# A change to a kernel

A Trainium2 kernel in raw Bass. Each change is traced through the code before it is run; then its result is given, and at the end why.

## The inputs

From the reference program:

~~~python
D_MODEL = 1024
BATCH = 1
SEQ = 512
DEPTH = 2
GRID_W = 64
CTX_LEN = 256
EPS = 1e-6
ROPE_BASE = 10000.0
HEAD_DIM = 64
SWA_HEADS = 6
SWA_KV_HEADS = 2
SWA_WINDOW = 128
SWA_BLOCK = 128
GDN_HEADS = 6
GDN_DK = 64
GDN_DV = 64
GDN_CONV = 5
GDN_CHUNK = 64
MLA_HEADS = 4
MLA_Q_RANK = 192
MLA_KV_RANK = 128
MLA_NOPE = 64
MLA_ROPE = 32
MLA_V = 64
MLA_BLOCK = 128
D_MIX = SWA_HEADS * HEAD_DIM + GDN_HEADS * GDN_DV + MLA_HEADS * MLA_V
GDN_QKV = 2 * GDN_HEADS * GDN_DK + GDN_HEADS * GDN_DV
PROJ_SPLITS = (SWA_HEADS * HEAD_DIM, SWA_KV_HEADS * HEAD_DIM, SWA_KV_HEADS * HEAD_DIM,
               GDN_QKV, GDN_HEADS * GDN_DV, 4 * GDN_HEADS,
               MLA_Q_RANK, MLA_KV_RANK, MLA_ROPE)
D_PROJ = sum(PROJ_SPLITS)
N_EXPERTS = 64
MOE_TOP_K = 8
MOE_GROUPS = 8
MOE_TOPK_GROUPS = 4
D_EXPERT = 256
D_SHARED = 256
ROUTED_SCALE = 2.5
MOE_BLOCK = 128
kernel_name = "hybrid_dit_hymba_swa_gdn_mla_moe"
~~~

The reference program's inputs, by name, type and shape:

~~~text
x: float32 [1, 512, 1024]
c: float32 [1, 1024]
ctx: float32 [1, 256, 1024]
c_ctx: float32 [1024]
ada_w: float32 [2, 1024, 6144]
ada_b: float32 [2, 6144]
mix_norm_pre: float32 [2, 1024]
mix_norm_post: float32 [2, 1024]
ffn_norm_pre: float32 [2, 1024]
ffn_norm_post: float32 [2, 1024]
w_in: float32 [2, 1024, 2552]
w_out: float32 [2, 1024, 1024]
swa_sink: float32 [2, 6]
gdn_conv_w: float32 [2, 5, 1152]
gdn_a_log: float32 [2, 2, 6]
gdn_dt_bias: float32 [2, 2, 6]
gdn_norm_w: float32 [2, 64]
mla_q_norm: float32 [2, 192]
mla_w_uq: float32 [2, 192, 384]
mla_kv_norm: float32 [2, 128]
mla_w_ukv: float32 [2, 128, 512]
router_w: float32 [2, 1024, 64]
router_bias: float32 [2, 64]
expert_w_gate: float32 [2, 64, 1024, 256]
expert_w_up: float32 [2, 64, 1024, 256]
expert_w_down: float32 [2, 64, 256, 1024]
shared_w_gate: float32 [2, 1024, 256]
shared_w_up: float32 [2, 1024, 256]
shared_w_down: float32 [2, 256, 1024]
~~~

## The kernel

This version passes the check below. Parts that the changes do not touch are left out, as marked.

~~~python
import numpy as np
import concourse.bass as bass
from concourse import mybir
from contextlib import ExitStack
F32 = mybir.dt.float32
I32 = mybir.dt.int32
ACT = mybir.ActivationFunctionType
ALU = mybir.AluOpType
AX = mybir.AxisListType
P = 128
D = 1024
DK = D // P
# ... lines 13 to 15 left out
NTOK = NT * P
EPS = 1e-6
GRID_W = 64
SWA_H, SWA_KV, HD = 6, 2, 64
GH = 6
MH, MNOPE, MROPE = 4, 64, 32
MQ = MNOPE + MROPE
QR, KVR = 192, 128
O_K = SWA_H * HD
# ... lines 25 to 37 left out
CHUNK = 64
NLEV = 6
NE, TOPK, DE = 64, 8, 256
NGRP, GSZ, TOPG = 8, 8, 4
# ... lines 42 to 45 left out
def shape_constants():
    parts, at = {}, {}
    i = np.arange(P)
    same = (i[:, None] // CHUNK) == (i[None, :] // CHUNK)
# ... lines 50 to 68 left out
    def rope(dim):
        half = dim // 2
# ... lines 71 to 89 left out
        at[k] = (n, n + v.shape[1])
# ... lines 91 to 97 left out
    at, n = {}, 0
    for k, w in COLS + ROWS:
        at[k] = (n, n + w)
# ... lines 101 to 151 left out
def build(nc, A, out):
    C_AT = shape_constants()[1]
    S_AT, NSMALL = small_layout()
    NCONST = max(b for _, b in C_AT.values())
    dram = lambda name, shape, dt=F32: nc.dram_tensor(name, shape, dt).ap()
# ... lines 157 to 159 left out
    cat_dram = dram("cat", (NTOK, D))
# ... lines 161 to 163 left out
    with outer:
        arena = Arena(outer.enter_context(nc.sbuf_tensor("arena", [P, ARENA_WORDS], F32)), ARENA_WORDS)
        sbuf = arena.take
        psum = outer.enter_context(nc.psum_tensor("psum", [P, 8, 512], F32))
# ... lines 168 to 172 left out
        def cst(name, a=0, b=None):
            lo, hi = C_AT[name]
            return const[:, lo + a:(lo + b if b is not None else hi)]
        def par(l, name, a=0, b=None):
            lo, hi = S_AT[name]
# ... lines 178 to 194 left out
        def phase_modulation():
            NB = 4
            st, S = ExitStack(), Sems(nc, "mod")
            with st:
# ... lines 199 to 205 left out
                with nc.Block() as block:
# ... lines 207 to 215 left out
                    def _(act):
                        act.wait_ge(cond_in, 16)
                        nc.scalar.activation(sc[:, :, :], cc[:, :, :], ACT.Silu).then_inc(silu_done, 1)
                        for b in range(NB):
                            act.wait_ge(prod, b + 1)
                            nc.scalar.copy(row[:, b], psum[:, b, :]).then_inc(row_ready, 1)
# ... lines 222 to 249 left out
        def make_rows(l, tag, kinds, rows):
            st, S = ExitStack(), Sems(nc, f"rows{tag}{l}")
            n_items = 2 * len(kinds)
            with st:
# ... lines 254 to 256 left out
                with nc.Block() as block:
                    @block.vector
                    def _(dve):
# ... lines 260 to 270 left out
                        for n in range(n_items):
                            if n >= 2:
                                dve.wait_ge(bcast, n - 1)
                            nc.vector.tensor_tensor(
                                diag[:, n % 2].rearrange("p (k c) -> p k c", c=P),
                                cst("ident").unsqueeze(1).to_broadcast([P, DK, P]),
                                col[:, n // 2, n % 2].unsqueeze(2).to_broadcast([P, DK, P]), ALU.mult).then_inc(diag_ready, 1)
# ... lines 278 to 306 left out
        def phase_front(l, nq, vb, featroom, lateroom):
# ... lines 308 to 322 left out
            with st:
# ... lines 324 to 351 left out
                prod, out_done, set_up, astep = S("prod"), S("out_done"), S("set_up"), S("astep")
# ... lines 353 to 362 left out
                with nc.Block() as block:
                    @block.sync
                    def _(sp):
# ... lines 366 to 380 left out
                        if l == 0:
                            for b in range(FULL, NBMAX, 8):
                                sp.dma_start(y_dram[b * P:(b + 8) * P, :].rearrange("(b p) d -> p b d", p=P),
                                             const[:, 0:D].unsqueeze(1).to_broadcast([P, 8, D])).then_inc(filled, 16)
# ... lines 385 to 409 left out
                    def _(act):
# ... lines 411 to 415 left out
                        def evict_chan(j, s):
# ... lines 417 to 420 left out
                            nc.scalar.copy(chan[:, j, a:a + w], bank(n, w)).then_inc(out_done, 1)
# ... lines 422 to 426 left out
                        def take_feat(j):
# ... lines 428 to 430 left out
                            nc.scalar.copy(feat[:, :, j * P:(j + 1) * P], flat.rearrange("p (i n) -> p i n", n=P)).then_inc(feat_ready, 1)
                        def evict_tok(i, c):
# ... lines 433 to 435 left out
                            if c == 0:
# ... lines 437 to 441 left out
                                nc.scalar.copy(p_[:, O_CKV:W_PATT], ps[:, W_VB + SWA_KV * HD:]).then_inc(out_done, 1)
                            elif c == 1:
# ... lines 444 to 446 left out
                                nc.scalar.activation(z_[:, 0:Z_A], ps[:, O_K:], ACT.Silu).then_inc(out_done, 1)
                            else:
                                nc.scalar.activation(z_[:, Z_A:], ps[:, 0:GH * HD - Z_A], ACT.Silu).then_inc(z_ready, 1)
                                nc.scalar.copy(p_[:, O_CQ:O_CKV], ps[:, GH * HD - Z_A:]).then_inc(out_done, 1)
# ... lines 451 to 454 left out
                        def take_unit(i):
# ... lines 456 to 459 left out
                            nc.scalar.copy(gkT[:, :, i * P:(i + 1) * P], flat[:, 384:768].rearrange("p (m n) -> p m n", n=P)).then_inc(u_out, 1)
                        def square_latent(i):
                            if i:
                                act.wait_ge(up_done, i)
                            act.wait_ge(out_done, number["tok", i, 2 if asked(i) else 0] + 1)
# ... lines 465 to 468 left out
                        def take_latent(i):
# ... lines 470 to 477 left out
                            nc.scalar.copy(skT[:, sl], psum[:, 0, 3 * P:4 * P]).then_inc(copied1, 1)
                        def take_heads(i):
# ... lines 480 to 483 left out
                            nc.scalar.copy(mkT[0:MQ, :, sl], psum[0:MQ, 1, :].rearrange("p (m n) -> p m n", n=P)).then_inc(copied2, 1)
# ... lines 485 to 529 left out
                    def _(dve):
# ... lines 531 to 559 left out
                        for j in range(NGT):
                            dve.wait_ge(out_done, 2 * j + 2)
# ... lines 562 to 577 left out
                        for i in range(NT):
# ... lines 579 to 581 left out
                            nc.vector.tensor_tensor(v, v, nrm[:, i].unsqueeze(2).to_broadcast([P, 12, HD]), ALU.mult).then_inc(unit_done, 1)
# ... lines 583 to 593 left out
                        for i in range(NT):
                            p_ = patt[:, i % 2]
                            lo = 0 if asked(i) else O_K
# ... lines 597 to 634 left out
                            nc.vector.tensor_copy(km[:, :, MNOPE:MQ], kr[:, :].unsqueeze(1).to_broadcast([P, MH, MROPE])).then_inc(qk_done, 1)
                            dve.wait_ge(qk_done, i + 1)
                    @block.tensor
                    def _(pe):
                        def item(it):
                            kind, a, b = it
                            n = number[it]
                            if n >= 4:
                                pe.wait_ge(out_done, n - 3)
# ... lines 644 to 688 left out
                        def up(i):
# ... lines 690 to 694 left out
                            if asked(i):
                                nc.tensor.matmul(psum[:, 2, 0:MH * MQ], cT[:, 0:P], wuq[:, 0, :], start=True, stop=False)
                                nc.tensor.matmul(psum[:, 2, 0:MH * MQ], cT[0:QR - P, P:2 * P], wuq[0:QR - P, 1, :], start=False, stop=True)
                            nc.tensor.matmul(psum[:, 3, :], cT[:, 2 * P:3 * P], wukv[:, :], start=True, stop=True).then_inc(up_done, 1)
                        def turn_heads(i):
                            pe.wait_ge(qk_done, i + 1)
                            for h in range(MH):
# ... lines 702 to 746 left out
        def phase_attention(l, nq, vb, sqT, skT, mqT, mkT, mv, cat):
            units = []
            for h in range(SWA_H + MH):
                for i in range(nq):
                    swa = h < SWA_H
# ... lines 752 to 758 left out
            NU = len(units)
            blocks = [(0, b) for b in range(4, 12)] + [(1, b) for b in range(4)] if l == 0 else [(1, b) for b in range(4, 12)]
            EVERY = NU // len(blocks)
            OUT, MOD = 6, 7
            st, S = ExitStack(), Sems(nc, f"at{l}")
            with st:
# ... lines 765 to 776 left out
                cat_out = S("cat_out")
                step, scored, nb_done, exp_done, turned, et_done, pv_done, out_done = (
                    S("step"), S("scored"), S("nb_done"), S("exp_done"), S("turned"), S("et_done"), S("pv_done"), S("out_done"))
                sflat = lambda u: psum[:, 2 * (u % 2):2 * (u % 2) + 2, :].rearrange("p b n -> p (b n)")
                span = lambda un: (512 - P * len(un[3]), 512 + CTXN)
                tflat = psum[:, 4:6, :].rearrange("p b n -> p (b n)")
                with nc.Block() as block:
                    @block.sync
                    def _(sp):
                        for n, (ml, b) in enumerate(blocks):
# ... lines 787 to 796 stand in the diff
                            h, i, swa, local, keys = units[u]
                            if u >= 2:
                                pe.wait_ge(exp_done, u - 1)
                            if swa:
                                g, j = h // 3, h % 3
                                q, k = sqT[:, j, i * P:(i + 1) * P], kz[:, g]
                            else:
                                q, k = mqT[0:MQ, h - SWA_H, i * P:(i + 1) * P], mkT[0:MQ, h - SWA_H, :]
# ... lines 805 to 814 left out
                        def values(u):
                            h, i, swa, local, keys = units[u]
                            pe.wait_ge(et_done, u + 1)
                            if u:
                                pe.wait_ge(out_done, u)
                            for c, kt in enumerate(keys):
                                v = vb[:, kt, (h // 3) * HD:(h // 3 + 1) * HD] if swa else mv[:, kt, h - SWA_H, :]
# ... lines 822 to 836 left out
                        for u in range(NU):
                            n, at = u // EVERY, u % EVERY
                            if u + 1 < NU:
# ... lines 840 to 847 left out
                        values(NU - 1)
                    @block.vector
                    def _(dve):
# ... lines 851 to 876 left out
                        def write(u):
                            h, i = units[u][0:2]
                            c = h * HD if h < SWA_H else (SWA_H + GH + h - SWA_H) * HD
                            dve.wait_ge(pv_done, u + 1)
                            nc.vector.tensor_scalar(cat[:, i, c:c + HD], psum[:, OUT, (u % 2) * HD:(u % 2 + 1) * HD], den[:, u % 4:u % 4 + 1], None,
                                                    ALU.mult).then_inc(out_done, 1)
                            dve.wait_ge(out_done, u + 1)
# ... lines 884 to 886 left out
                        for u in range(NU):
# ... lines 888 to 896 left out
                        if NU >= 2:
                            write(NU - 2)
                        norm(NU - 1)
                        write(NU - 1)
                    @block.scalar
                    def _(act):
# ... lines 903 to 914 left out
                        for g in range(SWA_KV):
                            nc.scalar.copy(kz[64 * g:64 * g + 64, g], skT[64 * g:64 * g + 64, :]).then_inc(kz_ready, 1)
                        for u in range(min(2, NU)):
                            exps(u)
                        for u in range(NU):
# ... lines 920 to 923 left out
                            nc.scalar.copy(ET[:, u % 2, 0:n], tflat[:, 0:n]).then_inc(et_done, 1)
                            m = u // EVERY
                            if m < len(blocks) and u % EVERY == 1:
# ... lines 927 to 929 left out
                                nc.scalar.copy(row[:, :], psum[:, MOD, :]).then_inc(row_ready, 1)
                            if u + 2 < NU:
                                exps(u + 2)
                S.end()
        def phase_gdn_prepare(l, vb, feat, gqT, gkT, U, WT, QT, IT, KO, gS):
            st, S = ExitStack(), Sems(nc, f"gp{l}")
            H2 = 2 * GH
            B0 = SWA_KV * HD
            GW = GH * CHUNK
            LAST = NLEV - 1
# ... lines 940 to 945 stand in the diff
                g = sbuf(st, "g", [P, NT, H2])
                na = sbuf(st, "na", [P, H2])
                gc = sbuf(st, "gc", [P, NT, H2])
                nb = sbuf(st, "nbg", [P, NT, H2])
                eg = sbuf(st, "eg", [P, NT, H2])
                ek = sbuf(st, "ek", [P, NT, H2])
                step, astep, g_ready, sums, gc_ready, eg_ready = (
                    S("step"), S("astep"), S("g_ready"), S("sums"), S("gc_ready"), S("eg_ready"))
# ... lines 954 to 959 stand in the diff
                    [S(f"{name}{c}") for c in range(4)] for name in ("x_prod", "x_done", "dt_prod", "dt_done", "tr_done", "d_done")]
                half = lambda r: slice(64 * r, 64 * r + 64)
                chain = lambda G, d: 2 * (G % 2) + d
                nth = lambda G, v: LAST * (G // 2) + v
                blk = lambda q, m: slice((3 * q + m) * CHUNK, (3 * q + m + 1) * CHUNK)
                v6 = lambda ap: ap.rearrange("p (b n) -> p b n", n=CHUNK)
                b6 = lambda ap: ap.unsqueeze(1).to_broadcast([P, GH, CHUNK])
# ... lines 967 to 972 stand in the diff
                        live = [(G, a + 1)] if G < NT else []
                        if G and a < 2:
                            live.append((G - 1, a + 4))
                        slots.append((G, a, live))
                with nc.Block() as block:
                    @block.scalar
                    def _(act):
# ... lines 980 to 992 left out
                        def gates(H):
                            for d in range(2):
                                act.wait_ge(rowed, 2 * H + d + 1)
                                nc.scalar.activation(KO[:, H, d], psum[:, d, 0:GW], ACT.Exp).then_inc(exp_done, 1)
                        def take_q(H):
                            for d in range(2):
                                act.wait_ge(q_turned, 2 * H + d + 1)
                                nc.scalar.copy(QT[:, H, d], psum[:, d, 0:GW]).then_inc(q_copied, 1)
                        def take_inverse(G, v):
                            for d in range(2):
                                c = chain(G, d)
                                act.wait_ge(tr_done[c], nth(G, v) + 1)
                                nc.scalar.copy(U[:, G, d], psum[:, 4 + c, 0:GW]).then_inc(d_done[c], 1)
                        def tail(G):
                            for d in range(2):
                                act.wait_ge(u_prod, 2 * G + d + 1)
                                nc.scalar.copy(U[:, G, d], psum[:, 4 + chain(G, d), 0:GW]).then_inc(u_copied, 1)
                            act.wait_ge(wt_prod, 2 * G + 2)
# ... lines 1011 to 1016 stand in the diff
                        for G, a, live in slots:
                            if a == 0 and G + 1 < NT:
# ... lines 1019 to 1024 stand in the diff
                                    take_inverse(T, v)
                            if a == 2 and G + 1 < NT:
                                take_inverse(G + 1, 0)
                    @block.gpsimd
                    def _(pool):
                        def scaled(out_, src, sc, i, d):
                            return nc.gpsimd.tensor_tensor(out_.rearrange("p (h e) -> p h e", e=HD), src.rearrange("p (h e) -> p h e", e=HD),
                                                           sc[:, i, d * GH:(d + 1) * GH].unsqueeze(2).to_broadcast([P, GH, HD]), ALU.mult)
                        def per_head(t, i, d):
                            return t[:, i, d * GH:(d + 1) * GH].rearrange("p (m q) -> p q m", q=2).unsqueeze(3).to_broadcast([P, 2, 3, CHUNK])
                        qmn = lambda ap: ap.rearrange("p (q m n) -> p q m n", q=2, m=3)
                        wide = lambda ap: ap.unsqueeze(1).unsqueeze(1).to_broadcast([P, 2, 3, CHUNK])
                        def exponents(H):
                            for d in range(2):
                                nc.gpsimd.tensor_tensor(qmn(KO[:, H, d]), wide(cst("reach", d * CHUNK, (d + 1) * CHUNK)),
                                                        per_head(g, H, d), ALU.mult).then_inc(trig_done, 1)
                                nc.gpsimd.tensor_tensor(qmn(U[:, H, d]), wide(cst("beyond", d * CHUNK, (d + 1) * CHUNK)),
# ... lines 1042 to 1044 left out
                                scaled(QT[:, H, d], feat[:, H, 0:GH * HD], eg, H, d).then_inc(qe_done, 1)
                        def first_level(H):
                            for d in range(2):
                                n = 2 * H + d
                                pool.wait_ge(lt_done, n + 1)
# ... lines 1050 to 1057 stand in the diff
                                n = 2 * H + d
                                if H >= 2:
                                    pool.wait_ge(wt_prod, n - 3)
                                scaled(kg[:, H % 2, d], feat[:, H, GH * HD:2 * GH * HD], eg, H, d).then_inc(kg_done, 1)
                                pool.wait_ge(it_done, n + 1)
# ... lines 1063 to 1075 left out
                    def _(pe):
# ... lines 1077 to 1082 left out
                        for r in range(2):
                            last = nc.tensor.matmul(psum[:, 2 + r, 0:NT * H2], cst("half", r * P, (r + 1) * P), gv, start=True, stop=True)
# ... lines 1085 to 1087 left out
                        def gate_rows(H):
                            for d in range(2):
# ... lines 1090 to 1092 left out
                                nc.tensor.matmul(psum[:, d, 0:GW], cst("chunk"), KO[:, H, d], start=True, stop=False)
                                nc.tensor.matmul(psum[:, d, 0:GW], cst("ident"), U[:, H, d], start=False, stop=True).then_inc(rowed, 1)
                        def products(H):
# ... lines 1096 to 1099 left out
                            for f, other in ((0, gkT), (1, gqT)):
                                for m in range(3):
                                    for q in range(2):
                                        for r in range(2):
                                            sl = slice(H * P + 64 * r, H * P + 64 * r + 64)
                                            last = nc.tensor.matmul(psum[half(r), 2 + q, (3 * f + m) * CHUNK:(3 * f + m + 1) * CHUNK],
                                                                    gkT[half(q), m, sl], other[half(q), m, sl], start=True, stop=True)
                            last.then_inc(kk_done, 1)
                        def turn_q(H):
                            for d in range(2):
                                n = 2 * H + d
                                pe.wait_ge(qe_done, n + 1)
                                pe.wait_ge(exp_done, n + 1)
                                for k in range(3):
                                    last = nc.tensor.transpose(psum[:, d, k * P:(k + 1) * P], QT[:, H, d, k * P:(k + 1) * P], cst("ident"))
# ... lines 1115 to 1127 stand in the diff
                                pe.wait_ge(x_done[c], nth(G, v - 1) + 1)
                                for m, q in heads:
                                    for r in range(2):
                                        b = blk(q, m)
                                        last = nc.tensor.matmul(psum[half(r), 4 + c, b], X[half(r), c, b], DT[half(r), G % 3, d, b], start=True, stop=True)
# ... lines 1133 to 1159 stand in the diff
                                for m, q in heads:
# ... lines 1161 to 1167 stand in the diff
                        turn_q(0)
                        turn_inverse(0, 0)
                        for G, a, live in slots:
# ... lines 1171 to 1176 stand in the diff
                                products(G + 1)
                            if a == 2 and G:
                                solve(G - 1)
                            for T, v in live:
                                correct(T, v)
                            if front:
                                turn_q(G + 1)
                            for T, v in live:
                                if v < LAST:
# ... lines 1186 to 1189 left out
                    def _(dve):
                        ch = Chain(dve, step)
                        ch(nc.vector.tensor_scalar(sp_[:, :, 0:H2], vb[:, :, B0:B0 + H2], -1.0, None, ALU.mult))
                        ch(nc.vector.tensor_tensor(sp_[:, :, H2:2 * H2], vb[:, :, B0 + H2:B0 + 2 * H2],
                                                   par(l, "dt_bias").unsqueeze(1).to_broadcast([P, NT, H2]), ALU.add))
                        dve.wait_ge(astep, 4)
                        ch(nc.vector.scalar_tensor_tensor(out=sp_[:, :, :], in0=sp_[:, :, :], scalar=0.0, in1=tmp[:, :, :], op0=ALU.max, op1=ALU.add))
                        nc.vector.scalar_tensor_tensor(out=g[:, :, :], in0=sp_[:, :, H2:2 * H2], scalar=-1.0,
                                                       in1=na[:, :].unsqueeze(1).to_broadcast([P, NT, H2]),
# ... lines 1199 to 1206 left out
                        def gated(H):
                            dve.wait_ge(kk_done, H + 1)
                            for d in range(2):
                                dve.wait_ge(exp_done, 2 * H + d + 1)
                                nc.vector.tensor_tensor(two(WT[:, H, d]), psum[:, 2:4, 0:192], two(KO[:, H, d]), ALU.mult).then_inc(lt_done, 1)
                                nc.vector.tensor_tensor(two(IT[:, H, d]), psum[:, 2:4, 192:384], two(KO[:, H, d]), ALU.mult).then_inc(it_done, 1)
                        def mask(G, v):
                            for d in range(2):
                                c = chain(G, d)
                                lo = (d * NLEV + v) * CHUNK
                                dve.wait_ge(x_prod[c], nth(G, v - 1) + 1)
                                nc.vector.tensor_tensor(v6(X[:, c]), v6(psum[:, 4 + c, 0:GW]), b6(cst("level", lo, lo + CHUNK)), ALU.mult).then_inc(x_done[c], 1)
                        def update(G, v):
                            for d in range(2):
                                c = chain(G, d)
                                dve.wait_ge(dt_prod[c], nth(G, v - 1) + 1)
                                nc.vector.tensor_tensor(DT[:, G % 3, d], DT[:, G % 3, d], psum[:, 4 + c, 0:GW], ALU.subtract).then_inc(dt_done[c], 1)
                        gated(0)
                        for G, a, live in slots:
# ... lines 1226 to 1229 left out
                            for T, v in live:
                                if v == 1:
                                    dve.wait_ge(dt1_done, 2 * T + 2)
                                update(T, v)
                S.end()
        def load_cat(sp, i, ct, sz, c_in):
            for a, b in ((0, SWA_H * HD), ((SWA_H + GH) * HD, D)):
                sp.dma_start(ct[:, i % 2, a:b], cat_dram[i * P:(i + 1) * P, a:b]).then_inc(c_in[i % 2], 16)
            sp.dma_start(sz[:, i % 2], gate_dram[i * P:(i + 1) * P, :]).then_inc(c_in[i % 2], 16)
        def phase_gdn_scan(l, nq, U, WT, QT, IT, KO, gS, ob, wo, ct, sz, w_in, c_in):
            NCC, NCL = CTXN // CHUNK, SEQ // CHUNK
# ... lines 1241 to 1243 left out
            half = lambda r: slice(64 * r, 64 * r + 64)
# ... lines 1245 to 1249 left out
            with st:
# ... lines 1251 to 1259 left out
                with nc.Block() as block:
# ... lines 1261 to 1267 left out
                    def _(pool):
                        nc.gpsimd.memset(state[:, :, :], 0.0).then_inc(zeroed, 1)
                        nc.gpsimd.memset(decayed[:, :, :], 0.0).then_inc(zeroed, 1)
                        for t in range(NSTEP):
                            if t:
                                for d in range(2):
                                    pool.wait_ge(s_done, 2 * (t - 1) + d + 1)
                                    i, r = orders[d][t] // 2, orders[d][t] % 2
                                    nc.gpsimd.tensor_tensor(decayed[:, d].rearrange("p (m e) -> p m e", e=HD),
                                                            state[:, d].rearrange("p (m e) -> p m e", e=HD),
                                                            gS[:, i, r, d].unsqueeze(2).to_broadcast([P, 3, HD]), ALU.mult).then_inc(dec_done, 1)
                            if t and wanted[t - 1] and second_visit(t - 1):
                                pool.wait_ge(dec_done, 2 * t)
                                pool.wait_ge(o_copied, 2 * n_out[t])
                                for d in range(2):
                                    i, r = orders[d][t - 1] // 2, orders[d][t - 1] % 2
                                    nc.gpsimd.tensor_tensor(ob[half(r), i], ob[half(r), i], late[half(r), t % 2], ALU.add).then_inc(added, 1)
# ... lines 1285 to 1287 left out
                        for d in range(2):
                            i, r = orders[d][NSTEP - 1] // 2, orders[d][NSTEP - 1] % 2
                            nc.gpsimd.tensor_tensor(ob[half(r), i], ob[half(r), i], late[half(r), NSTEP % 2], ALU.add).then_inc(added, 1)
                    @block.tensor
                    def _(pe):
                        pe.wait_ge(zeroed, 2)
                        for t in range(NSTEP):
                            at = [(d, orders[d][t] // 2, orders[d][t] % 2) for d in range(2)]
                            for d, i, r in at:
                                if t:
                                    pe.wait_ge(s_done, 2 * (t - 1) + d + 1)
                                for m in range(3):
                                    for q in range(2):
                                        col = slice(m * P + 64 * r, m * P + 64 * r + 64)
                                        last = nc.tensor.matmul(psum[half(r), q, m * HD:(m + 1) * HD], WT[half(q), i, d, col],
                                                                state[half(q), d, m * HD:(m + 1) * HD], start=True, stop=True)
                                last.then_inc(ws_done, 1)
                            if wanted[t]:
                                pe.wait_ge(o_copied, 2 * n_out[t])
                                for m in range(3):
                                    for q in range(2):
                                        for d, i, r in at:
                                            col = slice(m * P + 64 * r, m * P + 64 * r + 64)
                                            last = nc.tensor.matmul(psum[half(r), 2 + 2 * d + q, m * P:m * P + HD], QT[half(q), i, d, col],
                                                                    state[half(q), d, m * HD:(m + 1) * HD], start=(m == 0), stop=False)
                                last.then_inc(qs_done, 1)
                            for d, i, r in at:
                                pe.wait_ge(vn_done, 2 * t + d + 1)
                                for m in range(3):
                                    for q in range(2):
                                        h = 2 * m + q
                                        last = nc.tensor.matmul(psum[half(q), 6 + d, m * HD:(m + 1) * HD], KO[half(r), i, d, h * HD:(h + 1) * HD],
                                                                vn[half(r), h * HD:(h + 1) * HD], start=True, stop=True)
                                last.then_inc(sv_done, 1)
                            if wanted[t]:
                                pe.wait_ge(qs_done, n_out[t] + 1)
                                for m in range(3):
                                    for q in range(2):
                                        for d, i, r in at:
                                            h = 2 * m + q
                                            last = nc.tensor.matmul(psum[half(r), 2 + 2 * d + q, m * P:m * P + HD], IT[half(r), i, d, (3 * q + m) * CHUNK:(3 * q + m + 1) * CHUNK],
# ... lines 1329 to 1331 left out
                    def _(dve):
                        dve.wait_ge(zeroed, 2)
                        for t in range(NSTEP):
                            at = [(d, orders[d][t] // 2, orders[d][t] % 2) for d in range(2)]
                            for d, i, r in at:
# ... lines 1337 to 1339 left out
                                nc.vector.tensor_tensor(hq(vn[half(r), :]), hq(U[half(r), i, d]), me(psum[half(r), 0:2, 0:3 * HD]), ALU.subtract).then_inc(vn_done, 1)
# ... lines 1341 to 1346 left out
                    def _(act):
                        for t in range(NSTEP):
# ... lines 1349 to 1353 left out
                            for d in range(2):
                                i, r = orders[d][t] // 2, orders[d][t] % 2
                                dst = late[half(r), (t + 1) % 2] if second_visit(t) else ob[half(r), i]
                                nc.scalar.copy(hq(dst), psum[half(r), 2 + 2 * d:4 + 2 * d, :].rearrange("p q (m n) -> p q m n", n=P)[:, :, 0:3, 0:HD]).then_inc(o_copied, 1)
# ... lines 1358 to 1365 left out
        def phase_tail(l, nq, ob, W, dest, wk, idx, plan, route_keep, xg, gathered, xT, xT_ready, sz, w_in, c_in, T):
            st, S = ExitStack(), Sems(nc, f"tl{l}")
            S.all.extend(T.all)
            GW = GH * HD
# ... lines 1370 to 1377 left out
            with st:
# ... lines 1379 to 1436 left out
                with nc.Block() as block:
# ... lines 1438 to 1496 left out
                    def _(act):
# ... lines 1498 to 1502 left out
                        def take_cat(i):
# ... lines 1504 to 1506 left out
                            nc.scalar.copy(two(cT[:, i % 2]), psum[:, 0:2, :]).then_inc(cT_ready, 1)
# ... lines 1508 to 1516 left out
                        def take_h(i):
                            act.wait_ge(turned_c, i + 1)
                            act.dma_start(h2_dram[i * P:(i + 1) * P, :], hh[:, i % 2]).then_inc(h_out[i % 2], 16)
                            nc.scalar.copy(two(hT[:, i]), psum[:, 6:8, :]).then_inc(hT_ready, 1)
# ... lines 1521 to 1523 left out
                        def gate_shared(t):
# ... lines 1525 to 1528 left out
                            nc.scalar.copy(su_[:, t % 2], psum[:, 2 + t % 2, DE:2 * DE]).then_inc(up_done, 1)
                        def take_hidden(t):
# ... lines 1531 to 1533 left out
                            nc.scalar.copy(hTe[:, t % 2], psum[:, 7, 0:DE]).then_inc(hTe_ready, 1)
                        def take_shared(t):
# ... lines 1536 to 1541 left out
                            nc.scalar.copy(two(yb[:, r]), psum[:, 4:6, :]).then_inc(yb_ready, 1)
# ... lines 1543 to 1547 left out
                        def take_row(n):
                            j, s = spreads[n]
                            act.wait_ge(spread_done, n + 1)
                            nc.scalar.copy(two(rows[:, j, s]), psum[:, 4 + 2 * (n % 2):6 + 2 * (n % 2), :]).then_inc(row_copied, 1)
# ... lines 1552 to 1583 left out
                        for r in range(2):
                            act.wait_ge(first_turned, r + 1)
                            nc.scalar.copy(two(xT[:, r]), psum[:, 0:2, :]).then_inc(xT_ready, 1)
# ... lines 1587 to 1654 left out
                                last = nc.tensor.matmul(psum[:, 0, i * NE:(i + 1) * NE], cst("before") if j == i else cst("ones"), M[:, j],
                                                        start=(j == 0), stop=(j == i))
# ... lines 1657 to 1730 left out
                    def _(dve):
# ... lines 1732 to 1735 left out
                        def gate(i):
# ... lines 1737 to 1743 left out
                            V.tensor_tensor(hv(ct[:, i % 2, SWA_H * HD:(SWA_H + GH) * HD]), hv(sz[:, i % 2]),
                                            r1[:, i].unsqueeze(2).to_broadcast([P, GH, HD]), ALU.mult).then_inc(cat_ready, 1)
# ... lines 1746 to 1763 left out
                        def choose(i):
# ... lines 1765 to 1773 left out
                            other = gs[:, :].unsqueeze(1).to_broadcast([P, NGRP, NGRP])
# ... lines 1775 to 1793 left out
                        def diagonal(n):
# ... lines 1795 to 1797 left out
                            V.tensor_tensor(hh[:, n % 2].rearrange("p (k c) -> p k c", c=P), cst("ident").unsqueeze(1).to_broadcast([P, DK, P]),
                                            col[:, j, s].unsqueeze(2).to_broadcast([P, DK, P]), ALU.mult).then_inc(diag_ready, 1)
# ... lines 1800 to 1835 left out
                        V.tensor_tensor(sel[:, :, :], pos, tmpe[:, :].unsqueeze(1).to_broadcast([P, nq, NE]), ALU.add).then_inc(pos_taken, 1)
# ... lines 1837 to 1853 left out
                        for i in range(nq):
# ... lines 1855 to 1858 left out
                            V.tensor_tensor(bo[i % 2], cst("iota")[:, 0:NB].unsqueeze(1).to_broadcast([P, TOPK, NB]),
                                            b8[:, i].unsqueeze(2).to_broadcast([P, TOPK, NB]), ALU.is_equal).then_inc(same_ready, 1)
# ... lines 1861 to 1878 left out
        def phase_experts(l, nq, W, idx, plan, xs, ys, wk, route_keep, xg, gathered, xT, xT_ready):
# ... lines 1880 to 1882 left out
            with st:
# ... lines 1884 to 1898 left out
                with nc.Block() as block:
# ... lines 1900 to 1986 left out
                    def _(act):
                        def take_x(r):
                            nc.scalar.copy(xT[:, r].rearrange("p (b n) -> p b n", b=2), psum[:, 0:2, :]).then_inc(xT_ready, 1)
# ... lines 1990 to 1994 left out
                        with act.Fori(0, NB // 2) as i:
                            with act.If(pairs > i):
# ... lines 1997 to 2002 left out
                                for r in range(2):
# ... lines 2004 to 2006 left out
                                    nc.scalar.copy(yb[:, r, 0:512], psum[:, LEFT[r], :]).then_inc(ys_ready, 1)
# ... lines 2008 to 2010 left out
                        for r in range(2):
                            act.wait_ge(y_out[r], 16 * pairs + 16)
                            nc.scalar.copy(sg[:, r, 0:2], yb[:, r, 0:2]).then_inc(stores_done, 1)
# ... lines 2014 to 2043 left out
        def phase_combine(l, nq, dest, wk, xs, ys):
# ... lines 2045 to 2049 left out
            with st:
# ... lines 2051 to 2065 left out
                with nc.Block() as block:
# ... lines 2067 to 2095 left out
                    def _(act):
# ... lines 2097 to 2104 left out
                        for s in range(NS):
                            act.wait_ge(spread, s + 1)
                            nc.scalar.copy(rows[:, s].rearrange("p (c n) -> p c n", c=2), psum[:, 4 + 2 * s:6 + 2 * s, :]).then_inc(rows_ready, 1)
# ... lines 2108 to 2135 left out
                    def _(dve):
# ... lines 2137 to 2139 left out
                        for s in range(NS):
                            nc.vector.tensor_tensor(diag[:, s].rearrange("p (k c) -> p k c", c=P),
                                                    cst("ident").unsqueeze(1).to_broadcast([P, DK, P]),
                                                    col[:, s].unsqueeze(2).to_broadcast([P, DK, P]), ALU.mult).then_inc(diag_ready, 1)
# ... lines 2144 to 2177 left out
        def mixer(l, nq, outer_st):
            keep, feats, att = ExitStack(), ExitStack(), ExitStack()
            with keep:
                gS = sbuf(keep, "gS", [P, NT, 2, 2, 3])
                w0 = max(b for a, b in arena.used) + NT * GH * HD
                with feats:
                    featroom = sbuf(feats, "featroom", [P, NT * GCH + 6 * NTOK])
                    vb = sbuf(feats, "vb", [P, NT, W_VB])
                    with att:
                        lateroom = sbuf(att, "lateroom", [P, (4 + 2 * MH) * NTOK + NT * MH * HD])
                        feat, gqT, gkT, sqT, skT, mqT, mkT, mv = phase_front(l, nq, vb, featroom, lateroom)
                        cat = sbuf(att, "cat", [P, nq, D])
# ... lines 2190 to 2192 left out
                    U, WT, QT, IT, KO = [room(NT, 2, GH * HD) for _ in range(5)]
# ... lines 2194 to 2240 left out
    I = {k: _np.asarray(v) for k, v in inputs.items()}
# ... lines 2242 to 2283 left out
~~~

## The check

Each version is built for the chip and then run in the instruction-level simulator with its race detector on. The run must end, and the outputs must be finite and agree with the reference within bounds. A version can fail by a data race, a semaphore race, a deadlock, NaN or inf, wrong values, a read of memory that it has not written, or a refusal by the build. The simulator fills memory that was never written with NaN and refuses most reads of bytes that still belong to an earlier tile.

## Change 1, to the kernel above

~~~diff
--- before.py
+++ after.py
@@ -787,10 +787,11 @@
                             if n >= 2:
                                 sp.wait_ge(mod_prod, n - 1)
                             sp.dma_start(wa[:, n % 2], A["ada"][ml * 12 + b]).then_inc(wa_in[n % 2], 16)
-                        sp.wait_ge(out_done, NU)
-                        for a, b in ((0, SWA_H * HD), ((SWA_H + GH) * HD, D)):
-                            sp.dma_start(cat_dram[0:nq * P, a:b].rearrange("(i p) n -> p i n", p=P), cat[:, :, a:b]).then_inc(cat_out, 16)
-                        sp.wait_ge(cat_out, 32)
+                        for h in range(SWA_H + MH):
+                            sp.wait_ge(out_done, (h + 1) * nq)
+                            a = h * HD if h < SWA_H else (SWA_H + GH + h - SWA_H) * HD
+                            sp.dma_start(cat_dram[0:nq * P, a:a + HD].rearrange("(i p) n -> p i n", p=P), cat[:, :, a:a + HD]).then_inc(cat_out, 16)
+                        sp.wait_ge(cat_out, 16 * (SWA_H + MH))
                     @block.tensor
                     def _(pe):
                         def score(u):
@@ -940,6 +941,7 @@
             with st:
                 X = sbuf(st, "Xl", [P, 4, GW])
                 DT = sbuf(st, "DT", [P, 3, 2, GW])
+                DN = sbuf(st, "DN", [P, 2, GW])
                 kg = sbuf(st, "kg", [P, 2, 2, GW])
                 sp_ = sbuf(st, "softplus", [P, NT, 2 * H2])
                 tmp = sbuf(st, "softtmp", [P, NT, 2 * H2])
@@ -954,6 +956,7 @@
                 trig_done, rowed, exp_done, kk_done, lt_done, it_done, qe_done, q_turned, q_copied, ko_done, kg_done = (
                     S("trig_done"), S("rowed"), S("exp_done"), S("kk_done"), S("lt_done"), S("it_done"), S("qe_done"),
                     S("q_turned"), S("q_copied"), S("ko_done"), S("kg_done"))
+                moved, move_copied = S("moved"), S("move_copied")
                 masked, dt1_done, u_prod, wt_prod, u_copied, wt_copied = (
                     S("masked"), S("dt1_done"), S("u_prod"), S("wt_prod"), S("u_copied"), S("wt_copied"))
                 x_prod, x_done, dt_prod, dt_done, tr_done, d_done = [
@@ -967,6 +970,8 @@
                 two = lambda ap: ap.rearrange("p (q x) -> p q x", q=2)
                 flat = lambda ap: ap.rearrange("p i h -> p (i h)")
                 heads = [(m, q) for m in range(3) for q in range(2)]
+                other = lambda d, r: half(r if d == 0 else 1 - r)
+                DTN = lambda G, d: DT[:, G % 3, 0] if d == 0 else DN[:, G % 2]
                 slots = []
                 for G in range(NT + 1):
                     for a in range(3):
@@ -1011,6 +1016,9 @@
                             for d in range(2):
                                 nc.scalar.copy(WT[:, G, d].rearrange("p (m r c) -> p r m c", r=2, c=CHUNK),
                                                psum[:, 2:4, 192 * d:192 * d + 192].rearrange("p r (m c) -> p r m c", c=CHUNK)).then_inc(wt_copied, 1)
+                        def take_moved(G):
+                            act.wait_ge(moved, G + 1)
+                            nc.scalar.copy(DN[:, G % 2], psum[:, 4 + chain(G, 1), 0:GW]).then_inc(move_copied, 1)
                         gates(0)
                         take_q(0)
                         take_inverse(0, 0)
@@ -1019,6 +1027,7 @@
                                 gates(G + 1)
                                 take_q(G + 1)
                             if a == 2 and G:
+                                take_moved(G - 1)
                                 tail(G - 1)
                             for T, v in live:
                                 if v < LAST:
@@ -1050,8 +1059,14 @@
                                 if H >= 3:
                                     pool.wait_ge(wt_prod, 2 * (H - 3) + d + 1)
                                 lo = (1 - d) * NLEV * CHUNK
-                                nc.gpsimd.tensor_tensor(v6(DT[:, H % 3, d]), v6(WT[:, H, d]), b6(cst("level", lo, lo + CHUNK)), ALU.mult).then_inc(masked, 1)
-                                pool.wait_ge(masked, n + 1)
+                                if d == 0:
+                                    nc.gpsimd.tensor_tensor(v6(DT[:, H % 3, d]), v6(WT[:, H, d]), b6(cst("level", lo, lo + CHUNK)), ALU.mult).then_inc(masked, 1)
+                                    pool.wait_ge(masked, 3 * H + 1)
+                                else:
+                                    for r in range(2):
+                                        level = cst("level", lo, lo + CHUNK)[half(r)].unsqueeze(1).to_broadcast([CHUNK, GH, CHUNK])
+                                        nc.gpsimd.tensor_tensor(v6(DT[other(d, r), H % 3, d]), v6(WT[half(r), H, d]), level, ALU.mult).then_inc(masked, 1)
+                                        pool.wait_ge(masked, 3 * H + 2 + r)
                                 nc.gpsimd.tensor_tensor(v6(DT[:, H % 3, d]), b6(cst("unit")), v6(DT[:, H % 3, d]), ALU.subtract).then_inc(dt1_done, 1)
                         def keys(H):
                             for d in range(2):
@@ -1115,13 +1130,15 @@
                                 last.then_inc(q_turned, 1)
                         def lower(G, v):
                             for d in range(2):
-                                c = chain(G, d)
-                                pe.wait_ge(d_done[c], nth(G, v - 1) + 1)
-                                for m, q in heads:
+                                pe.wait_ge(d_done[chain(G, d)], nth(G, v - 1) + 1)
+                            for m, q in heads:
+                                b = blk(q, m)
+                                for d in range(2):
+                                    c = chain(G, d)
                                     for r in range(2):
-                                        b = blk(q, m)
-                                        last = nc.tensor.matmul(psum[half(r), 4 + c, b], WT[half(r), G, d, b], U[half(r), G, d, b], start=True, stop=True)
-                                last.then_inc(x_prod[c], 1)
+                                        last = nc.tensor.matmul(psum[other(d, r), 4 + c, b], WT[half(r), G, d, b], U[half(r), G, d, b], start=True, stop=True)
+                                    if (m, q) == heads[-1]:
+                                        last.then_inc(x_prod[c], 1)
                         def correct(G, v):
                             for d in range(2):
                                 c = chain(G, d)
@@ -1133,27 +1150,40 @@
                                 last.then_inc(dt_prod[c], 1)
                         def turn_inverse(G, v):
                             for d in range(2):
-                                c = chain(G, d)
                                 if v:
-                                    pe.wait_ge(dt_done[c], nth(G, v - 1) + 1)
+                                    pe.wait_ge(dt_done[chain(G, d)], nth(G, v - 1) + 1)
                                 else:
                                     pe.wait_ge(dt1_done, 2 * G + d + 1)
                                     if G >= 2:
                                         pe.wait_ge(u_copied, 2 * (G - 2) + d + 1)
-                                for m, q in heads:
+                            for m, q in heads:
+                                b = blk(q, m)
+                                for d in range(2):
+                                    c = chain(G, d)
                                     for r in range(2):
-                                        b = blk(q, m)
-                                        last = nc.tensor.matmul(psum[half(r), 4 + c, b], DT[half(r), G % 3, d, b], cst("unit")[half(r)], start=True, stop=True)
-                                last.then_inc(tr_done[c], 1)
+                                        last = nc.tensor.matmul(psum[half(r), 4 + c, b], DT[other(d, r), G % 3, d, b], cst("unit")[other(d, r)], start=True, stop=True)
+                                    if (m, q) == heads[-1]:
+                                        last.then_inc(tr_done[c], 1)
+                        def move_back(G):
+                            c = chain(G, 1)
+                            pe.wait_ge(dt_done[c], nth(G, LAST - 1) + 1)
+                            for m, q in heads:
+                                for r in range(2):
+                                    b = blk(q, m)
+                                    last = nc.tensor.matmul(psum[half(r), 4 + c, b], cst("unit")[other(1, r)], DT[other(1, r), G % 3, 1, b], start=True, stop=True)
+                            last.then_inc(moved, 1)
                         def solve(G):
                             pe.wait_ge(it_done, 2 * min(G + 3, NT))
                             for d in range(2):
                                 c = chain(G, d)
-                                pe.wait_ge(dt_done[c], nth(G, LAST - 1) + 1)
+                                if d == 0:
+                                    pe.wait_ge(dt_done[c], nth(G, LAST - 1) + 1)
+                                else:
+                                    pe.wait_ge(move_copied, G + 1)
                                 for m, q in heads:
                                     h = 2 * m + q
                                     for r in range(2):
-                                        last = nc.tensor.matmul(psum[half(r), 4 + c, h * HD:(h + 1) * HD], DT[half(r), G % 3, d, blk(q, m)],
+                                        last = nc.tensor.matmul(psum[half(r), 4 + c, h * HD:(h + 1) * HD], DTN(G, d)[half(r), blk(q, m)],
                                                                 feat[half(r), G, (2 * GH + h) * HD:(2 * GH + h + 1) * HD], start=True, stop=True)
                                 last.then_inc(u_prod, 1)
                                 pe.wait_ge(kg_done, 2 * G + d + 1)
@@ -1161,7 +1191,7 @@
                                     h = 2 * m + q
                                     for r in range(2):
                                         last = nc.tensor.matmul(psum[half(q), 2 + r, 192 * d + m * HD:192 * d + (m + 1) * HD],
-                                                                kg[half(r), G % 2, d, h * HD:(h + 1) * HD], DT[half(r), G % 3, d, blk(q, m)], start=True, stop=True)
+                                                                kg[half(r), G % 2, d, h * HD:(h + 1) * HD], DTN(G, d)[half(r), blk(q, m)], start=True, stop=True)
                                 last.then_inc(wt_prod, 1)
                         gate_rows(0)
                         products(0)
@@ -1171,6 +1201,8 @@
                             front = a == 0 and G + 1 < NT
                             if front:
                                 gate_rows(G + 1)
+                            if a == 2 and G:
+                                move_back(G - 1)
                             for T, v in live:
                                 lower(T, v)
                             if front:
~~~

### Trace

1. The hunks in order.
- Attention SP: one `cat_dram` store per head, after `out_done >= (h + 1) * nq`; final wait `cat_out >= 160`.
- New SBUF tile `DN` [P, 2, GW]; new semaphores `moved`, `move_copied`.
- New lambdas `other(d, r)` (half r for d = 0, half 1 - r for d = 1) and `DTN`.
- ACT: `take_moved(G)` copies PSUM bank `4 + chain(G, 1)` to `DN[:, G % 2]`, called before `tail(G - 1)`.
- Pool `first_level`: for d = 1, two 64-partition instructions that write `DT` on the opposite half; `masked` now counts 3 per H.
- PE `lower`, `turn_inverse`: loops reordered, banks 4 to 7, swapped halves for d = 1.
- PE `move_back(G)` new; `solve` reads `DTN` and waits `move_copied` for d = 1; `move_back(G - 1)` called at a == 2.

2. Attention store. `units` is built with `for h` outside and `for i in range(nq)` inside, so head h ends at unit (h + 1)·nq - 1. `write(u)` increments `out_done` once and then waits for it, so `out_done >= (h + 1) * nq` means all of head h's `cat[:, i, c:c + HD]` are written. Columns: h = 0 gives 0, h = 5 gives 320, h = 6 gives (6 + 6 + 0)·64 = 768, h = 9 gives 960; these equal `c` in `write`. Later writes go to other columns. Ten DMAs at 16 give 160 = `16 * (SWA_H + MH)`, waited only at the total. The append to `units` is left out; `NU = len(units)` agrees with one unit per (h, i).

3. Pool counts. H = 0: d = 0 brings `masked` to 1 (wait 1), d = 1 to 2 and 3 (waits 2, 3). H = 1: 4, 5, 6 against 3H + 1 = 4, 3H + 2 = 5, 3H + 3 = 6. Each increment is waited before the next, and the `unit` subtraction follows both halves. The inputs `WT[half(r), H, d]` and `level[half(r)]` start on the same partition; the output starts at 64 - 64r. The Trainium skill, GPSIMD Engine Reference, gives each core its own 16 partitions for ordinary compute; whether the build refuses an output on the other half is not stated. This is recorded as a possible refusal, not established.

4. Scope of the name `other`. Inside the PE function, `products` has `for f, other in ((0, gkT), (1, gqT))`. That binding is local to `products`; `lower`, `turn_inverse` and `move_back` resolve `other` to the lambda in `phase_gdn_prepare`. No clash arises.

5. Values with swapped halves, d = 1. `DT[other(1, r)]` holds chunk r. `turn_inverse` multiplies it by `unit[other]` into `psum[half(r)]`, so `U` stays in natural halves. `lower` reads `WT`, `U` at half(r) and writes `psum[other]`, so `X` is swapped like `DT`. `correct` reads `X[half(r)]`, `DT[half(r)]`, both swapped, and `update` subtracts in place. `move_back` uses `unit` as the stationary operand, so it copies without transposing into half(r). This holds if `unit` and `level` repeat on both halves; their construction is left out.

6. Schedule of `move_back`. LAST = 5. Slot (G, a) holds (G, a + 1) and, for a < 2, (G - 1, a + 4). So G - 1 gets v = 5 at slot (G, 1), and `move_back(G - 1)` at (G, 2) waits `dt_done[c] >= nth(G - 1, 4) + 1`: 5 for G - 1 = 0, 10 for G - 1 = 2. That is the last `update`, which is the last DVE read of bank `4 + c`. ACT `take_moved` waits `moved`, earlier ACT work waits only on earlier PE slots, and `solve` d = 1 waits `move_copied >= G + 1` before overwriting that bank. No wait cycle appears. Reuse of `DN[:, G % 2]`: `solve(G)` precedes `move_back(G + 2)` on PE; the Trainium skill, PSUM — Partial Sum Buffer, states that matmuls complete in program order, so `moved >= G + 3` covers those reads.

7. Row tiles and banks. The same page warns that two TensorE writes from different row tiles of one tiling mode into one bank and quadrant collide, and that software must order them. Row tile is the inputs' start partition, quadrants come from the output's partitions. In the old `lower` and `turn_inverse`, row half r always wrote output half r, so each bank × quadrant had one row tile. Does the new code keep that for each bank?
- `lower`, bank `4 + chain(G, 1)`: row half 0 writes partitions 64–127, row half 1 writes 0–63. Each quadrant has one row tile within the call. d = 0 uses another bank.
- `turn_inverse` d = 1: row half 1 writes partitions 0–63, row half 0 writes 64–127. Same pairing as `lower`.
- `correct` d = 1: row half r writes half r, the opposite pairing, but it waits `x_done[c]`, which follows `x_prod[c]`. The next `turn_inverse` waits `dt_done[c]`; the next `lower` waits `d_done[c]`.
- `move_back` follows `correct` through `dt_done[c]`; `solve` follows `move_back` through `move_copied`; `turn_inverse(G + 2, 0)` follows `solve(G)` through `u_copied`.
Every change of pairing sits behind a semaphore chain.

8. Increments moved into the interleaved loop. `x_prod[c]` and `tr_done[c]` attach to the last matmul of that d at `heads[-1]`, after r = 1. For d = 0 the increment comes while d = 1 matmuls still write, but into bank `4 + c + 1`; DVE `mask` and ACT `take_inverse` read only bank `4 + c`. Both waits now precede all matmuls. `take_inverse` increments both `d_done` in one call after `tr_done` of both d, which an earlier PE call gives, so hoisting creates no cycle. `dt1_done` for d = 1 needs `lt_done` and `wt_prod >= 2(H - 3) + 2`, both from earlier slots.

9. `solve` d = 1 dropped its `dt_done` wait; it is carried by `move_back` → `moved` → `move_copied`. Reuse of `DT[:, H % 3, 1]` by Pool waits `wt_prod >= 2(H - 3) + 2`, which comes after `move_back(H - 3)` on PE. The reuse of banks 2–3 by `solve` is untouched. `DN` adds 2·384·4 = 3072 bytes per partition; `ARENA_WORDS` and some of the other allocations are left out, so no total can be formed.

10. Weighing. Counts, waits, bank pairings and layouts close on printed lines. Two points remain open: the GpSimd instruction whose output starts on the other half from its inputs, where a build refusal would come first, and the 3 KiB of arena. The riskiest new access is that write to `DT[other(d, r), H % 3, d]`, ordered before its reader by `pool.wait_ge(masked, 3 * H + 2 + r)`. No printed line establishes a fault, so the version is forecast to pass.

Verdict before the run: it passes the check (chance of passing: 66 in 100).

### Result

The version failed with a data race.

~~~text
RaceCondition: Serialization hazard (Pool instruction with Q7 core 4 writing SBUF partitions 64-79 then Pool instruction with Q7 core 0 writing SBUF partitions 64-79): the earlier instruction is Pool instruction #35 and engine Pool is only synchronized with Pool instructions through #34 when the current instruction issues; two Q7 cores both reading, or both writing, the same 16 SBUF partitions at the same time can corrupt data and hang the Pool engine (seen on trn2 hardware). Make the Pool engine wait for the earlier instruction's completion before it issues the current one.
Earlier instruction:
I-4454 :  PL TensorTensor wait:S[gp0_masked]>=1 out=[dt.float32@arena_set+19678:[[53200, 128], [1, 384]]] in=[dt.float32@arena_set+1920:[[53200, 128], [0, 6], [1, 64]], dt.float32@arena_set+19678:[[53200, 128], [1, 384]]] op=AluOpType.subtract  update:S[gp0_dt1_done]++1
Current instruction:
I-4456 :  PL TensorTensor wait:S[gp0_lt_done]>=2 out=[dt.float32@arena_set+3424862:[[53200, 64], [1, 384]]] in=[dt.float32@arena_set+31438:[[53200, 64], [1, 384]], dt.float32@arena_set+896:[[53200, 64], [0, 6], [1, 64]]] op=AluOpType.mult  update:S[gp0_masked]++1
~~~

## Trying a fix

The earlier instruction, Pool #35 (`I-4454`), is the d = 0 subtract of `first_level(0)`: all 128 partitions, so core 4 writes 64-79. The current one, `I-4456`, is the d = 1 multiply with r = 0. Its output offset 3424862 is 64·53200 + 20062, and 20062 - 19678 = 384: partition 64 of the d = 1 slice. Cores are counted from the operand's start partition, so core 0 writes 64-79. `masked` >= 1 covers only the mask, #34; `lt_done` comes from DVE. The change's output on `other(d, r)` broke the matching core split. A repair must wait for #35, which raises `dt1_done` to 2H + 1, equal to `n` when d = 1. Waiting once before the r loop covers both halves and every H; the existing `masked` waits order the two multiplies and the final subtract.

~~~diff
--- before.py
+++ after.py
@@ -1064,4 +1064,5 @@
                                     pool.wait_ge(masked, 3 * H + 1)
                                 else:
+                                    pool.wait_ge(dt1_done, n)
                                     for r in range(2):
                                         level = cst("level", lo, lo + CHUNK)[half(r)].unsqueeze(1).to_broadcast([CHUNK, GH, CHUNK])
~~~

For d = 1, `dt1_done >= n` is reached by the preceding d = 0 subtract on Pool itself, so the wait cannot deadlock and no total changes. Both shifted multiplies then start with all earlier Pool work finished, and `masked >= 3 * H + 3` holds the last subtract. The main risk is a later fault hidden by this early stop, in the swapped PE row tiles or `move_back`; their printed pairings and waits close, which favours a pass. Chance of passing: 85 in 100.

The patched version passed the check.

The run confirms the cure: the shifted multiplies are ordered behind the d = 0 subtraction, and the later fault that the forecast allowed for did not show. It was not run on a chip. Given up is the overlap of that subtraction with the first d = 1 multiply.

## Why change 1 failed

The deciding rule is the message's: two Q7 cores must not both write, or both read, the same 16 partitions at once, even where the bytes differ. The Trainium skill, GPSIMD Engine Reference, adds that consecutive Pool instructions are no barrier between cores. Before the change the multiply spanned 128 aligned partitions, so each core kept its own. The message reports corruption and hangs on trn2 hardware; this kernel was not run on a chip.

The trace in hindsight. Step 3 stood on the right instruction and noted "the output starts at 64 - 64r", then asked only about a build refusal. It checked what follows each multiply ("Each increment is waited before the next") and never the Pool instruction before the r = 0 multiply. It cited the GPSIMD page for core ownership but skipped that page's warning that cores run ahead into the next instruction. Its reading of "its own 16 partitions" does not carry over to an operand that starts elsewhere than partition 0.

The printed loop shows the gap: the subtraction ends d = 0 with `.then_inc(dt1_done, 1)`, and d = 1 opens with `pool.wait_ge(lt_done, n + 1)`, on DVE work; the `wt_prod` wait that H >= 3 adds is on PE work. Step 10 named this write as riskiest but closed it against its reader alone, so its "Counts, waits, bank pairings and layouts close on printed lines" is false of the waits. The build accepted both the shifted output and `DN`, the two points that step 10 left open, and the patched version passed with both.

One count was loose: step 8's "`wt_prod >= 2(H - 3) + 2`" holds for d = 1 only when H >= 3.

To carry over. When a change moves the start partition of an input or output of a Pool compute instruction, count the cores from that start and compare them with those of the Pool instructions before and after it that may still be in flight. Where two different cores would both read, or both write, the same 16 partitions, the later instruction must wait for the completion of the earlier one, even where the bytes are disjoint.
